# A change to a kernel

A Trainium2 kernel in raw Bass. Each change is traced through the code before it is run; then its result is given, and at the end why.

## The inputs

From the reference program:

~~~python
D_MODEL = 1024
BATCH = 1
SEQ = 512
DEPTH = 2
N_MIXERS = 2
HEAD_DIM = 64
V_DIM = 2 * HEAD_DIM
N_HEADS = D_MODEL // V_DIM
QK_WIDTH = N_HEADS * 2 * HEAD_DIM
V_WIDTH = N_HEADS * V_DIM
ROT_DIM = HEAD_DIM // 4
ROPE_THETA = 500000.0
Q_BLOCK = 128
CONV_WIDTH = 3
CONV_DIM = D_MODEL
D_FF = 4 * D_MODEL
EPS = 1e-6
N_ATTN = (DEPTH + 1) // 2
N_CONV = DEPTH // 2
N_A_LAYERS = DEPTH // 2
N_B_LAYERS = DEPTH - N_A_LAYERS
DN_ALPHA = (2 * DEPTH) ** 0.25
DN_BETA = (8 * DEPTH) ** -0.25
SSD_EXPAND = 2
SSD_D_INNER = SSD_EXPAND * D_MODEL
SSD_HEAD_DIM = 64
SSD_N_HEADS = SSD_D_INNER // SSD_HEAD_DIM
SSD_N_GROUPS = 8
SSD_HEADS_PER_GROUP = SSD_N_HEADS // SSD_N_GROUPS
SSD_D_STATE = 128
SSD_CONV = 4
SSD_CHUNK = 128
SSD_GN = SSD_N_GROUPS * SSD_D_STATE
SSD_CONV_DIM = SSD_D_INNER + 2 * SSD_GN
SSD_IN_DIM = 2 * SSD_D_INNER + 2 * SSD_GN + SSD_N_HEADS
SSD_DT_MIN = 0.001
SSD_DT_MAX = 0.1
MLA_N_HEADS = D_MODEL // 128
MLA_Q_RANK = 384
MLA_KV_RANK = 256
MLA_NOPE = 128
def setup_inputs(seed=0):
    out = dict(first_inputs(seed))
    for name, value in second_inputs(seed + 1).items():
        if name != "x":
            out[name + "_2"] = value
    return out
def setup_inputs(seed=0):
    import zlib
    import numpy as np
    out = dict(_drawn_inputs(seed))
    spreads = {}
    factors = {'attn_lambda_q2': 8.0,
     'norm_mlp_post': 3.092,
     'ssd_conv_b_2': 8.0,
     'ssd_D_2': 8.0,
     'ssd_norm_g_2': 8.0,
     'kv_norm_g_2': 8.0,
     'kv_up_k_2': 3.083,
     'q_down_proj_2': 2.676,
     'q_norm_g_2': 8.0,
     'q_up_proj_2': 2.731,
     'ffn_conv_b_2': 6.678}
    for name, (base, spread) in spreads.items():
        noise = np.random.default_rng([zlib.crc32(name.encode()), seed]).standard_normal(out[name].shape)
        drawn = base * np.exp(spread * noise) if base else spread * noise
        out[name] = __import__('jax').numpy.asarray(drawn.astype(out[name].dtype))
    for name, factor in factors.items():
        out[name] = (out[name] * factor).astype(out[name].dtype)
    return out
~~~

## The kernel

This version passes the check below. Parts that the changes do not touch are left out, as marked.

~~~python
import math
from contextlib import ExitStack, contextmanager
import numpy as np
import concourse.bass as bass
from concourse import mybir
F32 = mybir.dt.float32
F32R = mybir.dt.float32r
I32 = mybir.dt.int32
ACT = mybir.ActivationFunctionType
ALU = mybir.AluOpType
AX_X = mybir.AxisListType.X
P = 128
T = 512
TB = T // P
D = 1024
DT_ = D // P
# ... lines 17 to 23 left out
HALF_ROT = 8
# ... lines 25 to 36 left out
FFN_T = FFN // P
FFN_HALVES = (10, 12)
MLA_NOPE, MLA_ROPE = 128, 64
# ... lines 40 to 62 left out
class Stage:
    def __init__(self, name, iters, slabs, ring):
        self.name, self.iters, self.slabs, self.ring = name, iters, slabs, ring
        self.first = None
# ... lines 67 to 71 left out
class Slab:
    def __init__(self, slot, k, width, source, use, freed):
        self.slot, self.k, self.width, self.source, self.use, self.freed = slot, k, width, source, use, freed
def loop(eng, n, start=0):
    return range(start, n)
SECTIONS = ("attention", "mlp 0", "conv", "mlp 1", "ssd", "ffn 0", "mla", "ffn 1")
def program(nc, a, out, sections=SECTIONS):
# ... lines 79 to 83 left out
    xT = sb("xT", [P, DT_, T])
    acc = sb("acc", [P, DT_, T])
# ... lines 86 to 101 left out
    tmp = sb("tmp", [P, 6, T])
# ... lines 103 to 106 left out
    ps = ctx.enter_context(nc.psum_tensor("ps", [P, 8, T], F32))
# ... lines 108 to 112 left out
    stat4, rstd4, half4 = sm[:, 0:4], sm[:, 4:8], sm[:, 8:12]
# ... lines 114 to 120 left out
    half_mean, shift_left, shift_sq = (ln[:, 4 * k:4 * k + 4] for k in range(3))
    def new(name):
        return ctx.enter_context(nc.semaphore(name))
    class s:
# ... lines 125 to 132 left out
        pre_sq = new("pre_sq")
        pre_sum = new("pre_sum")
        pre_stat = new("pre_stat")
# ... lines 136 to 140 left out
        cross_bc = new("cross_bc")
        acc_sq = new("acc_sq")
        half_sum = new("half_sum")
        factor_done = new("factor_done")
# ... lines 145 to 155 left out
        x_new = new("x_new")
# ... lines 157 to 270 left out
    def v(name, j=0):
        if isinstance(j, int):
            return vec[:, V[name] + j:V[name] + j + 1]
        return vec[:, bass.ds(j + V[name], 1)]
# ... lines 275 to 296 left out
    for section in sections:
# ... lines 298 to 307 left out
        elif section.startswith("mlp"):
            layer = int(section[-1])
# ... lines 310 to 313 left out
        elif section.startswith("ffn"):
            layer = int(section[-1])
# ... lines 316 to 379 left out
    def load_slabs(sp, first, end, behind=None):
# ... lines 381 to 391 left out
    class Split:
        def __init__(self):
            self.hi_next = self.lo_next = 0
# ... lines 395 to 401 left out
        def lo(self, pool, end):
            while self.lo_next < min(end, len(slabs)):
# ... lines 404 to 406 left out
                pool.tensor_tensor(wl[:, slab.slot, w], stg[:, slab.slot, w], wh[:, slab.slot, w].bitcast(F32),
                                   ALU.subtract).then_inc(s.lo_done, 1)
# ... lines 409 to 418 left out
    def wait_product(eng, st, pos, i):
        eng.wait_ge(s.multiplied, st.at(pos, i) + 1)
# ... lines 421 to 452 left out
    def tally(name, n):
        tallies[name] = tallies.get(name, 0) + n
        return tallies[name] - n
    class Dense:
        def __init__(self, st, xh, xl, parts, ready, kind, gather=None, from_parts=False, tail=0):
            self.gather, self.from_parts, self.tail = gather, from_parts, tail
            self.shift = gather == "sums"
            self.st, self.xh, self.xl, self.parts, self.ready, self.kind = st, xh, xl, parts, ready, kind
            self.tiles = len(st.slabs) // parts
            self.ring = 4 if tail else min(self.tiles, 4)
            self.bank = 4 if parts > 1 or (self.tiles > 4 and not tail) else 0
            self.full = DT_ - tail
            self.before = acc_before[0]
            acc_before[0] += self.full
            if self.shift:
                self.f0, self.sh0 = next_tally("gathered"), tally("shifted", DT_)
                self.v0 = {x: tally(x, n) for x, n in (("cross_stat", 3), ("cross_var", 3), ("cross_bc", 5))}
                self.sum_bank = 3 if parts > 1 else 7
            self.g0 = tally("sq_sum", self.full + 1 + 2 * tail) if gather else 0
            self.sq0 = tally("acc_sq", self.full + 2 * tail) if gather else 0
# ... lines 473 to 509 left out
        def tensor(self, pe):
            st = self.st
            for n, i, t in self.order()[self.early:]:
# ... lines 513 to 515 left out
                for q in range(self.parts):
                    pos = t * self.parts + q
                    multiply(pe, st, pos, i, ps[:, self.bank_of(n), :], self.xh, self.xl, x0, first=q == 0,
                             last=q == self.parts - 1, ready=self.between(pe, n, x0), j0=self.rows.get(n, 0))
# ... lines 520 to 548 left out
        def shift_spread(self, pe):
# ... lines 550 to 553 left out
            end.then_inc(s.cross_bc, 1)
        def shift_mean(self, dve):
# ... lines 556 to 558 left out
            dve.wait_ge(s.cross_bc, self.v0["cross_bc"] + 1)
        def shifts(self):
            return (2, 3, 4, 5, 0, 1, 6, 7) if self.ahead else (2, 0, 1, 3, 4, 5, 6, 7)
        def shift_tile(self, dve, n):
            shift = ps[:, self.sum_bank, :]
# ... lines 564 to 568 left out
        def wait_shift(self, eng, n):
            eng.wait_ge(s.shifted, self.sh0 + self.shifts().index(n) + 1)
# ... lines 571 to 657 left out
        def evict(self, dve, n, po, cols=slice(0, T)):
# ... lines 659 to 666 left out
        def vector(self, dve):
# ... lines 668 to 672 left out
            for j, i, t in self.order():
# ... lines 674 to 683 left out
                if self.gather:
                    dve.wait_ge(s.acc_sq, j + (self.sq0 + 1))
                    src = tmp[:, 4 + j % 2, :]
                    dve.wait_ge(s.sq_sum, j + (SEED + self.g0 + 1))
                    dve.tensor_tensor(gather, gather, src, ALU.add).then_inc(s.sq_sum, 1)
# ... lines 689 to 692 left out
        def done(self, eng, j):
            eng.wait_ge(s.acc_done, SEED + self.before + j + 1)
    tiles_before = [0]
    hidden_before = [0]
    class Up:
        def __init__(self, st, h, norm):
            self.norm = norm
            self.st, self.h, self.tiles = st, h, 4
            self.before = tiles_before[0]
            tiles_before[0] += self.tiles * st.iters
            self.hid = hidden_before[0]
            hidden_before[0] += self.tiles * st.iters
            self.sq = squares_before[0]
            squares_before[0] += self.tiles * st.iters
# ... lines 707 to 718 left out
        def scalar(self, act):
            for i in loop(act, self.st.iters):
                for t in range(4):
# ... lines 722 to 728 left out
                    act.activation(tile(bh, 4 * i + t), tmp[:, 2 + t % 2, :], ACT.Copy).then_inc(s.hid_hi, 1)
        def vector(self, dve):
            for i in loop(dve, self.st.iters):
                for t in range(4):
# ... lines 733 to 736 left out
                    dve.tensor_tensor(tile(bl, 4 * i + t), tmp[:, 2 + t % 2, :],
                                      tile(bh, 4 * i + t).bitcast(F32), ALU.subtract).then_inc(s.hid_lo, 1)
# ... lines 739 to 749 left out
    def half_columns(half):
        return slice(half * T // 2, (half + 1) * T // 2)
    class Reduction:
# ... lines 753 to 755 left out
        def __init__(self, n, width, eps, bank, bank_in=7, squares=None):
            self.bank_in = bank_in
            self.n, self.scale, self.eps, self.bank = n, 1.0 / width, eps, bank
            self.r, self.s0, self.p = Reduction.count, Reduction.stats, Reduction.pows
            self.q0 = Reduction.sq
            Reduction.count += 1
            Reduction.stats += n
            Reduction.pows += 1
            Reduction.sq += squares or n
        sq = 0
        def square(self, act, j, src, to):
            act.wait_ge(s.stat_used, SEED + self.s0 + j - 1)
            act.activation(tmp[:, to, :], src, ACT.Square).then_inc(s.stat_in, 1)
        def stat(self, pe, j):
            pe.wait_ge(s.stat_in, self.q0 + j + 1)
            src = tmp[:, 4 + j % 2, :]
# ... lines 772 to 779 left out
        def gpsimd(self, pool):
            pool.wait_ge(s.var_done, self.r + 1)
            pool.tensor_tensor(rstd4, stat4, half4, ALU.pow).then_inc(s.rstd_done, 1)
        def ready(self, eng):
            eng.wait_ge(s.bc_done, self.r + 1)
    class Deferred:
        def __init__(self, gain, layer):
            self.gain, self.layer = gain, layer
            self.h = tally("h", 2 * DT_)
            self.p0, self.a0 = tally("pre_sq", DT_), tally("pre_sum", DT_)
            self.s0 = tally("pre_stat", 1)
            self.f = tally("factor", 2)
        def square(self, act, j):
            if j > 1:
                act.wait_ge(s.pre_sum, self.a0 + j - 1)
            act.activation(tmp[:, 4 + j % 2, :], xT[:, j, :], ACT.Square).then_inc(s.pre_sq, 1)
        def add_up(self, pool, j):
            pool.wait_ge(s.pre_sq, self.p0 + j + 1)
            if j == 0:
                pool.tensor_copy(gather, tmp[:, 4, :]).then_inc(s.pre_sum, 1)
            else:
                pool.wait_ge(s.pre_sum, self.a0 + j)
                pool.tensor_tensor(gather, gather, tmp[:, 4 + j % 2, :], ALU.add).then_inc(s.pre_sum, 1)
        def stat(self, pe):
            pe.wait_ge(s.pre_sum, self.a0 + DT_)
# ... lines 805 to 807 left out
            end.then_inc(s.pre_stat, 1)
        def vector(self, dve):
            dve.wait_ge(s.pre_stat, self.s0 + 1)
            dve.tensor_scalar(r_two, ps[:, 7, 0:4], 1.0 / D, EPS, ALU.mult, ALU.add).then_inc(s.factor_done, 1)
            dve.wait_ge(s.factor_done, self.f + 1)
            dve.scalar_tensor_tensor(r_four, r_two, EPS, r_two, ALU.mult, ALU.mult).then_inc(s.factor_done, 1)
        def wait_factor(self, eng):
            eng.wait_ge(s.factor_done, self.f + 2)
        def ready(self, pe, k):
            pe.wait_ge(s.h_lo, self.h + k + 1)
    class DeferredSpread:
        def __init__(self, gain, layer):
            self.gain, self.layer = gain, layer
            self.red = Reduction(DT_ + 1, D, EPS, 7, bank_in=5, squares=DT_)
            self.h = tally("h", 2 * DT_)
        def ready(self, pe, k):
            pe.wait_ge(s.h_lo, self.h + k + 1)
    class Plain:
        gain = None
        def __init__(self):
            self.h = tally("h", 2 * DT_)
        def ready(self, pe, k):
            pe.wait_ge(s.h_lo, self.h + k + 1)
    class PreNorm:
        BANK = 4
        def __init__(self, gain, layer):
            self.gain, self.layer = gain, layer
            self.h = tally("h", DT_)
            self.g0, self.sq0 = tally("sq_sum", DT_ + 1), tally("acc_sq", DT_)
            self.v0 = {x: tally(x, 1) for x in ("cross_stat", "cross_var", "cross_rstd", "cross_bc")}
        def g(self, j):
            return v(self.gain, self.layer * DT_ + j)
        def scalar(self, act):
            split.hi(act, 1)
            act.wait_ge(s.vec_in, 16)
            for j in range(DT_):
                x_loaded(act, j)
                act.activation(hh[:, j, :], xT[:, j, :], ACT.Copy, scale=self.g(j)).then_inc(s.h_hi, 1)
                if j % 4 == 3:
                    split.hi(act, 2 + j // 4)
            for j in range(DT_):
                act.wait_ge(s.sq_sum, SEED + self.g0 + j)
                act.activation(ps[:, j % 2, :], xT[:, j, :], ACT.Square).then_inc(s.acc_sq, 1)
# ... lines 851 to 854 left out
        def vector(self, dve):
# ... lines 856 to 858 left out
            for j in range(DT_):
                dve.wait_ge(s.h_hi, self.h + j + 1)
                dve.scalar_tensor_tensor(hl[:, j, :], xT[:, j, :], self.g(j), hh[:, j, :].bitcast(F32), ALU.mult,
                                         ALU.subtract).then_inc(s.h_lo, 1)
# ... lines 863 to 876 left out
        def spread(self, pe):
# ... lines 878 to 880 left out
            end.then_inc(s.cross_bc, 1)
        def tables(self, dve):
            dve.wait_ge(s.cross_bc, self.v0["cross_bc"] + 1)
# ... lines 884 to 888 left out
        def gpsimd(self, pool):
            split.lo(pool, 3)
            pool.wait_ge(s.cross_var, self.v0["cross_var"] + 1)
            pool.tensor_tensor(rstd4, stat4, half4, ALU.pow).then_inc(s.cross_rstd, 1)
        def ready(self, pe, k):
            pe.wait_ge(s.h_lo, self.h + k + 1)
    class Crossing:
        STAT, SPREAD = (5, 9)
        def __init__(self, gain, layer, dense, then):
            self.gain, self.layer, self.dense, self.then = gain, layer, dense, then
            self.next = None
            d = dense
            self.tail = list(range(DT_ - d.tail, DT_))
            self.split_at = d.st.end
            if d.parts > 1:
                self.bank = {(0, 7): 7, (1, 7): 4}
                self.scratch = 6
            else:
                self.bank = {(0, 6): 4, (0, 7): 5, (1, 6): 6, (1, 7): 7}
                self.scratch = 4
            n = 2 * d.tail
            self.m0, self.e0 = tally("tail_mm", d.tail), tally("tail_acc", n)
# ... lines 911 to 916 stand in the diff
            d = self.dense
            st, cols = d.st, half_columns(half)
            for n in self.tail:
                i, t = n // d.tiles, n % d.tiles
                po = ps[:, self.bank[half, n], cols]
                self.bank_free(pe, half, n)
                x0 = 0
                for q in range(d.parts):
# ... lines 925 to 927 left out
                    for j in range(slab.k):
                        w = slice(j * slab.width, (j + 1) * slab.width)
                        end = product(pe, po, wh[:, slab.slot, w], wl[:, slab.slot, w], d.xh[:, x0 + j, cols],
                                      d.xl[:, x0 + j, cols], x0 + j == 0, q == d.parts - 1 and j == slab.k - 1)
# ... lines 932 to 938 left out
        def bank_free(self, pe, half, n):
# ... lines 940 to 942 left out
            if d.shift and d.parts == 1 and not d.ahead:
# ... lines 944 to 946 left out
        def head_products(self, pe, half):
            parts = self.next.head(pe)
            cols = half_columns(half)
# ... lines 950 to 967 left out
        def tensor(self, pe):
# ... lines 969 to 978 left out
            if not self.next:
# ... lines 980 to 991 left out
        def tail_square(self, act, half, n):
            bank, cols, k = self.bank[half, n], half_columns(half), self.number(half, n)
            act.wait_ge(s.tail_acc, self.e0 + k + 1)
            act.activation(ps[:, bank, cols], acc[:, n, cols], ACT.Square).then_inc(s.acc_sq, 1)
        def scalar(self, act):
            split.hi(act, self.split_at + self.ahead())
            for n in self.tail:
# ... lines 999 to 1011 stand in the diff
        def ahead(self):
            return self.next.ahead if self.next else 0
        def tail_out(self, dve, half, n):
            d, k = self.dense, self.number(half, n)
            if half == 0:
# ... lines 1017 to 1019 left out
            cols = half_columns(half)
            d.evict(dve, n, ps[:, self.bank[half, n], cols], cols).then_inc(s.tail_acc, 1)
        def tail_sum(self, dve, half, n):
            k, cols = self.number(half, n), half_columns(half)
            dve.wait_ge(s.acc_sq, self.q0 + k + 1)
            dve.wait_ge(s.sq_sum, self.a0 + k)
            room = self.squares[:, cols]
            dve.tensor_tensor(room, room, ps[:, self.bank[half, n], cols], ALU.add).then_inc(s.sq_sum, 1)
        def vector(self, dve):
            for n in self.tail:
                self.tail_out(dve, 0, n)
                self.tail_sum(dve, 0, n)
            self.variance(dve, 0)
            for j in range(self.early_firsts):
                self.first(dve, 0, j)
# ... lines 1035 to 1041 stand in the diff
                        self.first_low(dve)
# ... lines 1043 to 1049 stand in the diff
                        self.tail_out(dve, 1, DT_ - 1)
                    if half == 0 and j == total:
                        self.tail_sum(dve, 1, DT_ - 1)
                    if half == 0 and j == factor:
                        self.variance(dve, 1)
        early_firsts = 0
        def spread_mean(self, pe, half):
            pass
        def power(self, pool, half):
            b = slice(2 * half, 2 * half + 2)
            pool.wait_ge(s.cross_var, self.v1 + half + 1)
            pool.tensor_tensor(rstd4[:, b], stat4[:, b], half4[:, b], ALU.pow).then_inc(s.cross_rstd, 1)
        def low(self, eng, half, j):
            cols = half_columns(half)
            eng.wait_ge(s.h_hi, self.then.h + half * DT_ + j + 1)
            eng.tensor_tensor(hl[:, j, cols], self.source(j)[:, cols], hh[:, j, cols].bitcast(F32),
                              ALU.subtract).then_inc(s.h_lo, 1)
        def gpsimd(self, pool):
            if self.dense.ahead:
                split.lo(pool, self.split_at + self.ahead() - 1)
                self.power(pool, 0)
                split.lo(pool, self.split_at + self.ahead())
            else:
# ... lines 1073 to 1079 stand in the diff
                self.low(pool, 0, j)
                if j == 3:
                    self.power(pool, 1)
            split.lo(pool, self.split_at + self.ahead() + 1)
            for j in range(DT_):
                self.low(pool, 1, j)
            split.lo(pool, self.split_at + self.ahead() + self.next.more)
        def done(self, eng, j, half=1):
            eng.wait_ge(s.x_new, self.x + half * DT_ + j + 1)
    class SquareCrossing(Crossing):
        squares = gather
        def __init__(self, gain, layer, dense, then, factor=None):
            super().__init__(gain, layer, dense, then())
            self.factor = factor
            self.s1, self.v1, self.b1 = tally("cross_stat", 2), tally("cross_var", 2), tally("cross_bc", 2)
            self.n = tally("norm", 2 * DT_)
# ... lines 1096 to 1102 left out
        def spread(self, pe, half):
# ... lines 1104 to 1107 left out
            end.then_inc(s.cross_bc, 1)
        def source(self, j):
            return acc[:, j, :] if self.then.gain else xT[:, j, :]
        def high(self, act, half, j):
            cols = half_columns(half)
            act.wait_ge(s.x_new, self.x + half * DT_ + j + 1)
            if self.then.gain:
                g = v(self.then.gain, self.then.layer * DT_ + j)
                if half == 0 and j == 0:
                    act.activation(hh[:, j, cols], xT[:, j, cols], ACT.Copy, scale=g).then_inc(s.h_hi, 1)
                    return
                act.activation(hh[:, j, cols], xT[:, j, cols], ACT.Copy, scale=g)
                act.activation(acc[:, j, cols], xT[:, j, cols], ACT.Copy, scale=g).then_inc(s.h_hi, 1)
            else:
                act.activation(hh[:, j, cols], xT[:, j, cols], ACT.Copy).then_inc(s.h_hi, 1)
        def first_value(self, dve):
            pass
        def first_low(self, dve):
# ... lines 1126 to 1128 left out
            cols = half_columns(0)
            dve.wait_ge(s.h_hi, self.then.h + 1)
            dve.scalar_tensor_tensor(hl[:, 0, cols], xT[:, 0, cols], v(self.then.gain, self.then.layer * DT_),
                                     hh[:, 0, cols].bitcast(F32), ALU.mult, ALU.subtract).then_inc(s.h_lo, 1)
        def variance(self, dve, half):
# ... lines 1134 to 1136 left out
            if self.factor:
                self.factor.wait_factor(dve)
# ... lines 1139 to 1142 left out
        def first(self, dve, half, j):
            cols = half_columns(half)
            if j == 0:
                dve.wait_ge(s.cross_bc, self.b1 + half + 1)
            room = ps[:, self.scratch, 256 * (j % 2):256 * (j % 2) + 256]
            dve.scalar_tensor_tensor(room, acc[:, j, cols], v(self.gain, self.layer * DT_ + j),
                                     ps[:, self.bank[half, DT_ - 1], cols], ALU.mult, ALU.mult).then_inc(s.normed, 1)
        def second(self, dve, half, j):
            cols, k = half_columns(half), half * DT_ + j
            room = ps[:, self.scratch, 256 * (j % 2):256 * (j % 2) + 256]
            dve.wait_ge(s.normed, self.n + k + 1)
            dve.tensor_tensor(xT[:, j, cols], xT[:, j, cols], room, ALU.add).then_inc(s.x_new, 1)
    class LayerCrossing(Crossing):
        squares = gather2
        def __init__(self, gain, bias, layer, dense, last=False):
            super().__init__(gain, layer, dense, None if last else Plain())
            self.bias = bias
            self.s1, self.v1, self.b1 = (dense.v0[x] + 1 for x in ("cross_stat", "cross_var", "cross_bc"))
            self.n, self.c0 = tally("norm", 2 * DT_), tally("shifted", 2 * DT_)
            self.l0 = tally("ln_small", 4)
            self.f1 = dense.f0 + dense.summed()
            if dense.ahead:
# ... lines 1165 to 1170 stand in the diff
                pe.wait_ge(s.shifted, self.dense.sh0 + DT_)
        def stat(self, pe, half):
            n0 = half * T // 2
            parts = [(gather, 0)] + [(acc[:, n, :], 0) for n in range(self.dense.summed(), DT_)] + [(gather2, 2)]
            pe.wait_ge(s.gathered, self.f1)
            if half and self.dense.parts == 1:
                pe.wait_ge(s.sq_sum, self.a0 + self.number(1, DT_ - 2) + 1)
            for k, (src, to) in enumerate(parts):
                if k == 1:
                    pe.wait_ge(s.tail_acc, self.e0 + self.number(half, DT_ - 1) + 1)
                if src is gather2:
                    pe.wait_ge(s.sq_sum, self.a0 + self.number(half, DT_ - 1) + 1)
                for b in range(2):
                    c = n0 + b * P
                    end = pe.matmul(self.sums(half, to + b), src[:, c:c + P], ones[:, 0:1],
# ... lines 1186 to 1188 left out
        def spread_half(self, pe, half, src, to):
            for b in range(2):
                c = 2 * half + b
                end = pe.transpose(to[:, b * P:(b + 1) * P], src[:, c:c + 1].to_broadcast([P, P]), ident)
            return end
        def mean(self, half):
            bank = self.bank[half, DT_ - 1] if half else 5 if self.dense.parts > 1 else self.bank[0, DT_ - 2]
            return ps[:, bank, half_columns(1 - half)]
        def rstd(self, half):
            return ps[:, self.bank[half, DT_ - 1], half_columns(half)]
# ... lines 1199 to 1214 stand in the diff
                act.activation(hh[:, j, cols], acc[:, j, cols], ACT.Identity, bias=b, scale=g).then_inc(s.h_hi, 1)
                if k == 0:
                    return
            act.activation(xT[:, j, cols], acc[:, j, cols], ACT.Identity, bias=b, scale=g).then_inc(s.x_new, 1)
        def first_value(self, dve):
            cols = half_columns(0)
            g, b = v(self.gain, self.layer * DT_), v(self.bias, self.layer * DT_)
            dve.wait_ge(s.normed, self.n + 1)
            dve.tensor_scalar(xT[:, 0, cols], acc[:, 0, cols], g, b, ALU.mult, ALU.add).then_inc(s.x_new, 1)
        def first_low(self, dve):
            self.low(dve, 0, 0)
        def low(self, eng, half, j):
            self.done(eng, j, half)
            super().low(eng, half, j)
        def variance(self, dve, half):
            dve.wait_ge(s.cross_stat, self.s1 + half + 1)
            b = slice(2 * half, 2 * half + 2)
            dve.tensor_scalar(shift_left[:, b], self.sums(half, 0, 2), 1.0 / D, None, ALU.mult)\
                .then_inc(s.ln_small, 1)
            dve.wait_ge(s.ln_small, self.l0 + 2 * half + 1)
            dve.scalar_tensor_tensor(shift_sq[:, b], self.sums(half, 0, 2), 1.0 / D, shift_left[:, b], ALU.mult,
                                     ALU.mult).then_inc(s.ln_small, 1)
            dve.wait_ge(s.ln_small, self.l0 + 2 * half + 2)
            dve.scalar_tensor_tensor(stat4[:, b], self.sums(half, 2, 2), 1.0 / D, shift_sq[:, b], ALU.mult,
# ... lines 1239 to 1252 stand in the diff
    SCORED = {3: (1, 2), 2: (5, 6), 0: (5, 6), 1: (8, 8)}
    MAXED = {3: 1, 2: 3, 0: 3, 1: 4}
    SCORE = {(c, 3): (c, 0) for c in range(2)} | {(c, 2): (2 + c, 0) for c in range(2)}
    SCORE |= {(c, 0): (2 + c, 384) for c in range(2)} | {(c, 1): (4, 256 * c) for c in range(2)}
    def score_place(h, c, b):
        return (6, 0) if (c, b) == (1, 1) and 0 < h < HEADS - 1 else SCORE[c, b]
    POFF = {0: 0, 1: 128, 2: 384, 3: 768}
    def attended(eng_transpose, src, done):
        for kt in (0, 1, 3, 2):
            bank, off = TRI[kt]
            for b in range(kt, TB):
                end = eng_transpose(ps[:, bank, off + (b - kt) * P:off + (b - kt + 1) * P],
                                    src[:, POFF[b] + kt * P:POFF[b] + (kt + 1) * P], ident)
            if kt != 1:
                end.then_inc(done, 1)
    class DiffAttention:
# ... lines 1269 to 1272 left out
        def __init__(self, st, h):
            self.st, self.h = st, h
# ... lines 1275 to 1328 left out
        def rotate(self, sp, h, c):
# ... lines 1330 to 1334 left out
            for base in (0, 64):
                for half in range(2):
                    to, src = (slice(base + x * HALF_ROT, base + (x + 1) * HALF_ROT) for x in (half, 1 - half))
                    sp.dma_start(tmp[to, 3 + c, :], tmp[src, c, :]).then_inc(s.rotated[c], 16)
# ... lines 1339 to 1349 left out
        def tensor(self, pe):
# ... lines 1351 to 1355 left out
            for c in range(3):
                multiply(pe, self.st, c, 0, ps[:, 5 + c, :], hh, hl, 0,
                         ready=(lambda j: self.h.ready(pe, j), None, norm)[c])
# ... lines 1359 to 1398 left out
        def exps(self, act, h):
            for n, b in enumerate(ORDER):
                act.wait_ge(s.negmax, 4 * h + MAXED[b])
                for c in range(2):
                    bank, off = score_place(h, c, b)
                    w = (b + 1) * P
                    act.activation(self.prob[c][:, POFF[b]:POFF[b] + w], ps[:, bank, off:off + w], ACT.Exp,
                                   bias=nm[:, 2 * n + c:2 * n + c + 1], scale=64 ** -0.5,
                                   accum_out=den[:, 2 * n + c:2 * n + c + 1]).then_inc(s.exp_done, 1)
        def raw(self, act, h, c, more=True):
            wait_product(act, self.st, c, h)
            act.activation(tmp[:, c, :], ps[:, 5 + c, :], ACT.Copy).then_inc(s.raw_done, 1)
            if more:
                hi_after(act, self.st, c, h)
        def probs_hi(self, act, h):
            for b in range(3):
                act.wait_ge(s.at_done, 3 * h + b + 1)
                act.activation(bh[:, self.A_ + b, 0:TRI_W[b]], ps[:, b, 0:TRI_W[b]], ACT.Copy).then_inc(s.at_hi, 1)
# ... lines 1417 to 1421 left out
        def qk_hi(self, act, h):
            act.wait_ge(s.rope_done, 6 * h + 3)
            act.activation(bh[:, self.Q_, :], tmp[:, 0, :], ACT.Copy).then_inc(s.qk_hi, 1)
            act.wait_ge(s.rope_done, 6 * h + 6)
            act.activation(bh[:, self.K_, :], tmp[:, 1, :], ACT.Copy).then_inc(s.qk_hi, 1)
        def v_hi(self, act, h):
            act.wait_ge(s.vt_done, h + 1)
            act.wait_ge(s.cross_rstd, 1)
            for b in range(TB):
                k = slice(b * P, (b + 1) * P)
                act.activation(bh[:, self.V_, k], ps[:, 7, k], ACT.Copy, scale=rstd4[:, b:b + 1]).then_inc(s.v_hi, 1)
        def out_hi(self, act, h):
            act.wait_ge(s.ot_done, h + 1)
            act.activation(tile(bh, h), ps[:, 7, :], ACT.Copy, scale=subg).then_inc(s.ot_hi, 1)
# ... lines 1436 to 1487 left out
        def probs_lo(self, dve, h):
            for b in range(3):
                dve.wait_ge(s.at_hi, 3 * h + b + 1)
                w = slice(0, TRI_W[b])
                dve.tensor_tensor(bl[:, self.A_ + b, w], ps[:, b, w], bh[:, self.A_ + b, w].bitcast(F32),
                                  ALU.subtract).then_inc(s.at_lo, 1)
# ... lines 1494 to 1508 left out
        def qk_lo(self, dve, h):
            dve.wait_ge(s.qk_hi, 2 * h + 1)
            dve.tensor_tensor(bl[:, self.Q_, :], tmp[:, 0, :], bh[:, self.Q_, :].bitcast(F32),
                              ALU.subtract).then_inc(s.qk_lo, 1)
            dve.wait_ge(s.qk_hi, 2 * h + 2)
            dve.tensor_tensor(bl[:, self.K_, :], tmp[:, 1, :], bh[:, self.K_, :].bitcast(F32),
                              ALU.subtract).then_inc(s.qk_lo, 1)
        def v_low(self, dve, h):
            dve.wait_ge(s.v_hi, TB * h + TB)
            for b in range(TB):
                k = slice(b * P, (b + 1) * P)
                dve.scalar_tensor_tensor(bl[:, self.V_, k], ps[:, 7, k], rstd4[:, b:b + 1],
                                         bh[:, self.V_, k].bitcast(F32), ALU.mult, ALU.subtract).then_inc(s.v_lo, 1)
        def out_lo(self, dve, h):
            dve.wait_ge(s.ot_hi, h + 1)
            dve.scalar_tensor_tensor(tile(bl, h), ps[:, 7, :], subg, tile(bh, h).bitcast(F32),
                                     ALU.mult, ALU.subtract).then_inc(s.ot_lo, 1)
# ... lines 1526 to 1559 left out
        def ready(self, pe, k):
            pe.wait_ge(s.ot_lo, SEED + k + 1)
    class ShortConv:
        r, r_squared = cb[:, 0, :], cb[:, 1, :]
        def __init__(self, st, h):
            self.st, self.h = st, h
            self.hid = hidden_before[0]
            hidden_before[0] += DT_
# ... lines 1568 to 1584 left out
        def scalar(self, act):
            for j in range(DT_):
                act.wait_ge(s.stat_used, SEED + self.h.red.s0 + j - 1)
                act.activation(ps[:, 6 + j % 2, :], xT[:, j, :], ACT.Square).then_inc(s.stat_in, 1)
            for i in loop(act, 4):
                for u in range(2):
                    if i == 0 and u == 0:
                        split.hi(act, self.st.at(2, 1))
                        self.h.red.ready(act)
                        act.activation(self.r, ps[:, 7, :], ACT.Copy).then_inc(s.conv_factor, 1)
                        act.activation(self.r_squared, ps[:, 7, :], ACT.Square).then_inc(s.conv_factor, 1)
                    act.wait_ge(s.conv_u, 2 * i + (SEED + u + 1))
                    act.activation(tmp[:, 3 * u + 2, :], tmp[:, 3 * u + 1, :], ACT.Copy,
                                   scale=v("conv_w", 16 + 2 * i + u)).then_inc(s.conv_scaled, 1)
                    hi_after(act, self.st, 3 * u + 1, i)
                    act.wait_ge(s.gated, 2 * i + (SEED + u + 1))
                    act.activation(tile(bh, 2 * i + u), tmp[:, 3 * u, :], ACT.Copy).then_inc(s.hid_hi, 1)
# ... lines 1602 to 1622 left out
        def vector(self, dve):
# ... lines 1624 to 1626 left out
            for i in loop(dve, 4):
                for u in range(2):
# ... lines 1629 to 1647 left out
                    dve.tensor_tensor(tile(bl, 2 * i + u), t0, tile(bh, 2 * i + u).bitcast(F32),
                                      ALU.subtract).then_inc(s.hid_lo, 1)
# ... lines 1650 to 1652 left out
    class GatedUp:
        def __init__(self, st, layer, tile0, h):
            self.fresh = tile0 == 0
            self.st, self.w0, self.b0, self.h = st, layer * 3 * 2 * FFN_T + tile0, layer * 2 * FFN_T + tile0, h
            self.before = tally("ffn_bank", 4 * st.iters)
            self.n = tally("ffn_tiles", 2 * st.iters)
            self.hid = hidden_before[0]
            hidden_before[0] += 2 * st.iters
# ... lines 1661 to 1674 left out
        def scalar(self, act):
            for i in loop(act, self.st.iters):
                for u in range(2):
                    act.wait_ge(s.hid_lo, 2 * i + (self.hid + u - 1))
                    for n in range(2):
                        wait_product(act, self.st, 2 * u + n, i)
                        act.activation(tmp[:, 3 * u + n, :], ps[:, 2 * u + n, :], ACT.Identity,
                                       bias=v("ffn_b", 2 * i + (self.b0 + n * FFN_T + u)),
                                       scale=self.taps(n, 2, i, u)).then_inc(s.ffn_scaled, 1)
                        hi_after(act, self.st, 2 * u + n, i)
                    act.wait_ge(s.conv_read, 4 * i + (SEED + self.before + 2 * u + 1))
                    act.activation(tmp[:, 3 * u + 2, :], tmp[:, 3 * u, :], ACT.Tanh, scale=0.5).then_inc(s.ffn_gate, 1)
                    act.wait_ge(s.ffn_hidden, 2 * i + (self.n + u + 1))
                    act.activation(tile(bh, 2 * i + u), tmp[:, 3 * u + 1, :], ACT.Copy).then_inc(s.hid_hi, 1)
        def vector(self, dve):
            for i in loop(dve, self.st.iters):
                for u in range(2):
# ... lines 1692 to 1705 left out
                    dve.tensor_tensor(tile(bl, 2 * i + u), value, tile(bh, 2 * i + u).bitcast(F32),
                                      ALU.subtract).then_inc(s.hid_lo, 1)
        def gpsimd(self, pool):
            lo_stage(pool, self.st)
    class Latents:
# ... lines 1711 to 1713 left out
        scale = (MLA_NOPE + MLA_ROPE) ** -0.5
        q_scale = oss
        def __init__(self, st, h):
            self.st, self.h = st, h
            self.kv = Reduction(2, KV_RANK, EPS, 6)
            self.q = Reduction(3, Q_RANK, EPS, 6)
            self.v0 = {x: tally(x, 2) for x in ("cross_var", "cross_rstd")}
            self.b0 = tally("cross_bc", 1)
# ... lines 1722 to 1742 left out
        def spread(self, pe):
# ... lines 1744 to 1746 left out
            end.then_inc(s.cross_bc, 1)
# ... lines 1748 to 1864 left out
    class LatentAttention:
# ... lines 1866 to 1871 left out
        scale = (MLA_NOPE + MLA_ROPE) ** -0.5
        def __init__(self, st, lat):
            self.st, self.lat = st, lat
# ... lines 1875 to 1981 left out
        def exps(self, act, h):
            for n, b in enumerate((3, 2, 0, 1)):
# ... lines 1984 to 1986 left out
                act.activation(self.prob[:, POFF[b]:POFF[b] + w], ps[:, bank, off:off + w], ACT.Exp,
                               bias=nm[:, n:n + 1], scale=Latents.q_scale[:, b:b + 1],
# ... lines 1989 to 2007 left out
        def value_views(self):
            for n, bank in enumerate(self.V_BANK):
                for e in range(2):
                    src = ps[:, bank, :].rearrange("p (b e c) -> p b e c", b=2, e=2)[:, :, e, :]
# ... lines 2012 to 2113 left out
        def ready(self, pe, k):
# ... lines 2115 to 2117 left out
    class StepSizes:
        def __init__(self, st, ssd):
            self.st, self.ssd = st, ssd
# ... lines 2121 to 2198 left out
    class Ssd:
# ... lines 2200 to 2206 left out
        def __init__(self, st, half, steps, before):
            self.before = before
            self.st, self.g0, self.i0, self.steps = st, GROUPS // 2 * half, half, steps
        def bank_of(self, i, pos):
            return (4, 6, 7)[pos - 3] if i + self.g0 == 0 and pos > 2 else pos % 3
        def project(self, pe, i, pos, ready=None):
# ... lines 2213 to 2329 left out
        def scaled(self, act, i, n):
# ... lines 2331 to 2338 left out
            act.activation(tmp[:, 1 + n, :], ps[:, self.bank_of(i, n), :], ACT.Identity, bias=self.conv_col(i, n, 4),
                           scale=self.conv_col(i, n, 3)).then_inc(s.sc_scaled, 1)
# ... lines 2341 to 2348 left out
        def bc_high(self, act, i, n):
# ... lines 2350 to 2352 left out
            act.activation(bh[:, self.B_ + n, :], tmp[:, 1 + n, :], ACT.Copy).then_inc(s.bc_hi, 1)
# ... lines 2354 to 2361 left out
        def x_copy(self, act, i):
            for c in range(2):
                act.wait_ge(s.x_nat, 2 * (i + self.g0) + c + 1)
                act.activation(self.x_turned[:, c, :], ps[:, 3 + c, :], ACT.Copy).then_inc(s.x_copied, 1)
        def head_exps(self, act, j, k):
# ... lines 2367 to 2369 left out
            for r in range(TB):
# ... lines 2371 to 2373 left out
                act.activation(e, e, ACT.Exp, bias=neg_cum[:, c:c + 1]).then_inc(s.e_done, 1)
        def y_copy(self, act, i, p):
# ... lines 2376 to 2378 left out
            act.activation(self.y[p], ps[:, 6, :], ACT.Copy).then_inc(s.y_copied, 1)
# ... lines 2380 to 2389 left out
        def y_high(self, act, i):
            for p in range(2):
                act.wait_ge(s.y_norm, 2 * (i + self.g0) + p + 1)
                act.activation(tile(bh, 2 * i + p), self.y[p], ACT.Copy).then_inc(s.y_hi, 1)
# ... lines 2394 to 2462 left out
        def mask_sums(self, eng, j, pair):
            eng.wait_ge(s.decay_in[pair], 32 * (j + 1))
            for k in (2 * pair, 2 * pair + 1):
                flat = self.decay[k].rearrange("p a t -> p (a t)")
                for blocks in (self.decay[k][:, 0:2, 0:P], flat[:, 896:1152].rearrange("p (a t) -> p a t", a=2)):
                    eng.tensor_tensor(blocks, blocks, causal, ALU.add).then_inc(s.e_arg, 1)
# ... lines 2469 to 2494 left out
        def bc_low(self, dve, i, n):
            dve.wait_ge(s.bc_hi, 2 * (i + self.g0) + n + 1)
            dve.tensor_tensor(bl[:, self.B_ + n, :], tmp[:, 1 + n, :], bh[:, self.B_ + n, :].bitcast(F32),
                              ALU.subtract).then_inc(s.bc_lo, 1)
# ... lines 2499 to 2528 left out
        def y_low(self, dve, i):
            j = i + self.g0
            for p in range(2):
                dve.wait_ge(s.y_hi, 2 * j + p + 1)
                dve.tensor_tensor(tile(bl, 2 * i + p), self.y[p], tile(bh, 2 * i + p).bitcast(F32),
                                  ALU.subtract).then_inc(s.y_lo, 1)
# ... lines 2535 to 2613 left out
        def ready(self, pe, k):
            pe.wait_ge(s.y_lo, SEED + 2 * self.g0 + k + 1)
    class Start:
        def __init__(self, norm):
            self.norm = norm
# ... lines 2619 to 2639 left out
        def vector(self, dve):
# ... lines 2641 to 2657 left out
            dve.scalar_tensor_tensor(lam, self.norm.attention.lam_exp, -LAMBDA_INIT, lam2[:, 0:1],
                                     ALU.add, ALU.subtract).then_inc(s.lam_done, 1)
            dve.wait_ge(s.lam_done, 5)
        def scalar(self, act):
            self.norm.scalar(act)
        def tensor(self, pe):
            pass
        def gpsimd(self, pool):
            self.norm.gpsimd(pool)
            split.lo(pool, lead(stream[0]))
# ... lines 2668 to 2680 stand in the diff
    def add(step):
        steps.append(step)
        return step
    x, h, d = None, None, None
    for n, section in enumerate(sections):
        last = n == len(sections) - 1
        following = "" if last else sections[n + 1]
# ... lines 2688 to 2693 left out
        if section == "attention":
# ... lines 2695 to 2697 left out
            d = att.out = add(Dense(st_o, bh, bl, 1, att.ready, "copy", "squares", tail=2))
            d.begin(2, (5, 6, 3, 0, 1, 2))
            crossing = add(SquareCrossing("mix_post", 0, d, next_input))
            x, h = crossing.done, crossing.then
        elif section == "conv":
            hid = hidden_before[0]
            crossing.next = add(ShortConv(st_conv, h))
            d = add(Dense(st_cout, bh, bl, 1, hidden_ready(hid), "copy", "squares", tail=2))
            crossing = add(SquareCrossing("mix_post", 1, d, next_input))
            x, h = crossing.done, crossing.then
        elif section.startswith("mlp"):
            layer = int(section[-1])
# ... lines 2710 to 2718 left out
            crossing = add(SquareCrossing("mlp_post", layer, d, next_input, factor=norm))
            x, h = crossing.done, crossing.then
        elif section.startswith("ffn"):
            layer = int(section[-1])
            for half in range(2):
                up, down = st_ffn[layer, half]
                hid = hidden_before[0]
                first = add(GatedUp(up, layer, half * FFN_HALVES[0], h))
                if half == 0:
                    crossing.next = first
                kind = ("residual",) if half == 0 else ("add", "sums", False, 1)
                d = add(Dense(down, bh, bl, 2, hidden_ready(hid), *kind))
            h = crossing = add(LayerCrossing("ln_ffn_g", "ln_ffn_b", layer, d, last=last))
            x = h.done
        elif section == "mla":
            crossing.next = add(Latents(st_lat, h))
            lat = add(LatentAttention(st_mla, crossing.next))
            d = lat.out = add(Dense(st_mo, bh, bl, 1, lat.ready, "residual", "sums", tail=2))
            d.begin(2, (4, 7, 0, 1, 2, 3))
            h = crossing = add(LayerCrossing("ln_mix_g", "ln_mix_b", 1, d))
            x = h.done
        elif section == "ssd":
            sizes = add(StepSizes(st_dt, st_ssd[0][0]))
            crossing.next = sizes
            for half in range(2):
                ssd = add(Ssd(st_ssd[half][0], half, sizes, d))
                kind = ("residual", None, True) if half == 0 else ("add", "sums", False, 2)
                d = ssd.out = add(Dense(st_ssd[half][1], bh, bl, 1, ssd.ready, *kind))
# ... lines 2747 to 2753 stand in the diff
            steps[0].sync(sp)
            def behind(sp, n):
                h, c = divmod(n - RING - att.st.first, 3)
                if 0 <= h < HEADS and c < 2:
                    att.rotate(sp, h, c)
                if slabs[n].freed == st_ssd[0][0].at(4, 0):
# ... lines 2760 to 2768 left out
            steps[-1].sync(sp)
        @block.gpsimd
        def _(pool):
# ... lines 2772 to 2774 left out
            for step in steps[:-1]:
                step.gpsimd(pool)
        @block.scalar
        def _(act):
            for step in steps[:-1]:
# ... lines 2780 to 2842 left out
        for half in range(2):
# ... lines 2844 to 2864 left out
~~~

## The check

Each version is built for the chip and then run in the instruction-level simulator with its race detector on. The run must end, and the outputs must be finite and agree with the reference within bounds. A version can fail by a data race, a semaphore race, a deadlock, NaN or inf, wrong values, a read of memory that it has not written, or a refusal by the build. The simulator fills memory that was never written with NaN and refuses most reads of bytes that still belong to an earlier tile. The race detector takes semaphore waits and drains, with what follows from them, as order. Queue order serves between TensorE's matmuls and transposes, except in the row-tile case below; on another engine it does not order a compute instruction's write after an earlier compute instruction's read, whatever the distance. It also counts as data races, when nothing orders them, two engines on one PSUM bank and 32-partition quadrant, reads included; two matmuls from different row tiles of one tiling mode into one bank and quadrant; and two Pool instructions in which different Q7 cores both read or both write the same 16 partitions, the cores being counted from each operand's start partition. A wait on an engine's compute instruction covers its earlier compute instructions. Most reads of SBUF or PSUM bytes last written under another tensor's name are refused, padding included.

## Change 1, to the kernel above

~~~diff
--- before.py
+++ after.py
@@ -911,6 +911,7 @@
             self.q0, self.a0 = d.sq0 + d.full, SEED + d.g0 + d.full + 1
             self.r0 = tally("cross_rstd", 2)
             self.x = tally("x", 2 * DT_)
+            self.own = DT_
         def number(self, half, n):
             return half * len(self.tail) + n - self.tail[0]
         def tail_products(self, pe, half):
@@ -999,13 +1000,15 @@
                 self.tail_square(act, 0, n)
             for n in self.tail[:-1]:
                 self.tail_square(act, 1, n)
-            for j in range(DT_):
+            for j in range(self.own):
+                if not self.next:
+                    self.copy_factors(act, j)
                 self.high(act, 0, j)
                 if j == (1 if self.next else 0):
                     self.tail_square(act, 1, DT_ - 1)
             if self.next:
                 split.hi(act, self.split_at + self.ahead() + 1)
-            for j in range(DT_):
+            for j in range(self.own):
                 self.high(act, 1, j)
             if self.next:
                 split.hi(act, self.split_at + self.ahead() + self.next.more)
@@ -1035,7 +1038,7 @@
             for n in self.tail[:-1]:
                 self.tail_out(dve, 1, n)
             for half in range(2):
-                for j in range(DT_):
+                for j in range(self.own):
                     if half or j >= self.early_firsts:
                         self.first(dve, half, j)
                     if half == 0 and j == 1 and self.next:
@@ -1043,7 +1046,7 @@
                     self.second(dve, half, j)
                     if half == 0 and j == 0 and self.next:
                         self.first_value(dve)
-                    out, total, factor = (1, 2, 5) if self.next else (0, 1, 3)
+                    out, total, factor = (1, 2, 5) if self.next else (0, 1, 2)
                     if half == 0 and j == out:
                         for n in self.tail[:-1]:
                             self.tail_sum(dve, 1, n)
@@ -1073,7 +1076,7 @@
                 split.lo(pool, self.split_at + self.ahead())
                 self.power(pool, 0)
             if not self.next:
-                self.power(pool, 1)
+                self.last_tiles(pool)
                 return
             pool.wait_ge(s.h_lo, self.then.h + 1)
             for j in range(1, DT_):
@@ -1165,6 +1168,11 @@
                 self.STAT, self.SPREAD = 11, 15
             tally("gathered", dense.summed())
             self.h = 0 if last else self.then.h
+            if last:
+                self.own = DT_ - 2
+                tally("cross_bc", 4)
+                self.copied, self.sub0, self.mul0, self.out0 = (tally(x, 4) for x in ("factor", "pre_stat",
+                                                                                      "pre_sum", "pre_sq"))
         def bank_free(self, pe, half, n):
             super().bank_free(pe, half, n)
             if self.dense.parts == 1 and (half, n) == (1, DT_ - 1):
@@ -1199,16 +1207,67 @@
         def spread_mean(self, pe, half):
             pe.wait_ge(s.ln_small, self.l0 + 2 * half + 1)
             self.spread_half(pe, half, shift_left, self.mean(half)).then_inc(s.cross_bc, 1)
+            self.spread_again(pe, half, 0, shift_left)
         def spread(self, pe, half):
             pe.wait_ge(s.cross_rstd, self.r0 + half + 1)
             self.spread_half(pe, half, rstd4, self.rstd(half)).then_inc(s.cross_bc, 1)
+            self.spread_again(pe, half, 1, rstd4)
         def sums(self, half, first, count=1):
             bank, at = 6 if self.dense.parts > 1 else self.bank[1, DT_ - 2] if half else 0, T // 2 + 4 * half + first
             return ps[:, bank, at:at + count]
+        def second_spread(self, n):
+            return ps[:, 2, half_columns(n)]
+        def spread_again(self, pe, half, n, src):
+            if not self.next:
+                if half:
+                    pe.wait_ge(s.factor_done, self.copied + n + 1)
+                self.spread_half(pe, half, src, self.second_spread(n)).then_inc(s.cross_bc, 1)
+        def copy_of(self, half, n):
+            return tmp[:, half, half_columns(n)]
+        def copy_factors(self, act, j):
+            def copy(half, n, ready):
+                act.wait_ge(s.cross_bc, self.b1 + ready)
+                act.activation(self.copy_of(half, n), self.second_spread(n), ACT.Copy).then_inc(s.factor_done, 1)
+            if j == 0:
+                copy(0, 0, 2)
+                copy(0, 1, 4)
+            if j == 4:
+                copy(1, 0, 6)
+            if j == 5:
+                copy(1, 1, 8)
+        def last_tiles(self, pool):
+            def shift(half, k):
+                m = acc[:, self.own + k, half_columns(half)]
+                pool.wait_ge(s.factor_done, self.copied + 2 * half + 1)
+                pool.tensor_tensor(m, m, self.copy_of(half, 0), ALU.subtract).then_inc(s.pre_stat, 1)
+            def scale(half, k):
+                j, cols = self.own + k, half_columns(half)
+                m = acc[:, j, cols]
+                pool.wait_ge(s.factor_done, self.copied + 2 * half + 2)
+                pool.wait_ge(s.pre_stat, self.sub0 + 2 * half + k + 1)
+                pool.tensor_tensor(m, m, self.copy_of(half, 1), ALU.mult).then_inc(s.pre_sum, 1)
+                pool.wait_ge(s.pre_sum, self.mul0 + 2 * half + k + 1)
+                g, b = v(self.gain, self.layer * DT_ + j), v(self.bias, self.layer * DT_ + j)
+                pool.tensor_scalar(xT[:, j, cols], m, g, b, ALU.mult, ALU.add).then_inc(s.pre_sq, 1)
+            shift(0, 0)
+            shift(0, 1)
+            scale(0, 0)
+            self.power(pool, 1)
+            scale(0, 1)
+            shift(1, 0)
+            shift(1, 1)
+            scale(1, 0)
+            scale(1, 1)
+        LAST_ORDER = (0, 1, 2, 6, 3, 4, 5, 7)
+        def last_done(self, eng, j, half):
+            if j < self.own:
+                eng.wait_ge(s.x_new, self.x + half * self.own + j + 1)
+            else:
+                eng.wait_ge(s.pre_sq, self.out0 + 2 * half + j - self.own + 1)
         def source(self, j):
             return xT[:, j, :]
         def high(self, act, half, j):
-            cols, k = half_columns(half), half * DT_ + j
+            cols, k = half_columns(half), half * self.own + j
             act.wait_ge(s.normed, self.n + k + 1)
             g, b = v(self.gain, self.layer * DT_ + j), v(self.bias, self.layer * DT_ + j)
             if self.next:
@@ -1239,14 +1298,14 @@
                                      ALU.subtract).then_inc(s.cross_var, 1)
         def first(self, dve, half, j):
             if j == 0:
-                dve.wait_ge(s.cross_bc, self.b1 + (4 if half else 1))
+                dve.wait_ge(s.cross_bc, self.b1 + ((4 if self.next else 7) if half else 1))
             m = acc[:, j, half_columns(half)]
             dve.tensor_tensor(m, m, self.mean(half), ALU.subtract).then_inc(s.shifted, 1)
         def second(self, dve, half, j):
-            k = half * DT_ + j
+            k = half * self.own + j
             m = acc[:, j, half_columns(half)]
             if j == 0:
-                dve.wait_ge(s.cross_bc, self.b1 + 2 * half + 2)
+                dve.wait_ge(s.cross_bc, self.b1 + (2 * half + 2 if self.next else 4 * half + 3))
             dve.wait_ge(s.shifted, self.c0 + k + 1)
             dve.tensor_tensor(m, m, self.rstd(half), ALU.mult).then_inc(s.normed, 1)
     ORDER = (3, 2, 0, 1)
@@ -2668,13 +2727,13 @@
     def x_loaded(eng, j):
         eng.wait_ge(s.x_in[j // 2], 16)
     class Finish:
-        def __init__(self, waits):
-            self.waits = waits
+        def __init__(self, crossing):
+            self.crossing = crossing
         def sync(self, sp):
             for half in range(2):
                 cols = half_columns(half)
-                for j in range(DT_):
-                    self.waits(sp, j, half)
+                for j in self.crossing.LAST_ORDER:
+                    self.crossing.last_done(sp, j, half)
                     sp.dma_start(out[j * P:(j + 1) * P, cols], xT[:, j, cols]).then_inc(s.out_done, 16)
             sp.wait_ge(s.out_done, 16 * 2 * DT_)
     steps = []
@@ -2747,7 +2806,7 @@
                 d.begin(3, ((3, 4, 5, 6, 3, 4, 5, 6), (0, 1, 2, 3, 4, 5))[half], half == 1)
             h = crossing = add(LayerCrossing("ln_mix_g", "ln_mix_b", 0, d))
             x = h.done
-    steps.append(Finish(x))
+    steps.append(Finish(crossing))
     with nc.Block() as block:
         @block.sync
         def _(sp):
~~~

### Trace

1. The hunks, in order.
   - `Crossing.__init__`: `self.own = DT_`, a tile count.
   - `Crossing.scalar`: loops run over `self.own`. Without `next`, `copy_factors(act, j)` precedes each half-0 `high`.
   - `Crossing.vector`: loops over `own`, and `factor` goes from 3 to 2 for the last crossing.
   - `Crossing.gpsimd`: `power(pool, 1)` becomes `last_tiles(pool)`.
   - `LayerCrossing.__init__`: with `last`, `own = 6` and tallies of 4 on `cross_bc`, `factor`, `pre_stat`, `pre_sum`, `pre_sq`.
   - New helpers: `spread_again` (PE into PSUM bank 2), `copy_factors` (ACT from bank 2 to `tmp[:,0]` and `tmp[:,1]`), `last_tiles` (Pool on `acc` and `xT` tiles 6 and 7), `last_done`.
   - `high`, `first`, `second`: index `k` uses `own`; the `cross_bc` targets are renumbered.
   - `Finish`: takes the crossing and follows `LAST_ORDER`.

2. Shape of the last crossing. The last section is "ffn 1", whose second `Dense` has `("add", "sums", False, 1)` and `parts` 2. So `tail` = [7], `self.bank = {(0, 7): 7, (1, 7): 4}`, sums lie in bank 6, `mean(0)` in bank 5, `rstd(0)` in bank 7, and `mean(1)` and `rstd(1)` both in bank 4. `sum_bank` is 3. `self.next` stays None.

3. `cross_bc` numbering. Per half, `spread_mean` gives +1 and its `spread_again` +1; `spread` gives +1 and its `spread_again` +1. From `b1`: mean(0)=1, again=2, rstd(0)=3, again=4, mean(1)=5, again=6, rstd(1)=7, again=8. The body of `tensor` is left out, but the consumers fix mean before rstd in half 0 (`first` waits 1, `second` formerly 2). New targets: `first` 1 and 7, `second` 3 and 4*1+3=7, copies 2, 4, 6, 8. Each target names the right event. `first(1)` waiting 7 also keeps DVE off bank 4 until PE has written `rstd(1)`, so that count closes.

4. Is bank 2 free at its first new write? Its last user is `GatedUp`, through `ps[:, 2 * u + n, :]` with u=1, n=0. The down products wait for `hidden_ready`, which follows those reads, and the statistics follow the products. `Dense` with parts 2 starts at bank 4. Nothing printed writes bank 2 later, so the old contents give no conflict.

5. Bank 2 between PE and ACT, half 0. `second_spread(n)` is `ps[:, 2, half_columns(n)]`: n=0 gives columns 0:256, n=1 gives columns 256:512, both in the one 2 KiB bank and over all four quadrants.
   PE: transposes into columns 0:256 raise `cross_bc` to b1+2. Then `spread(0)` executes `pe.wait_ge(s.cross_rstd, self.r0 + half + 1)`, spreads rstd into bank 7, and `spread_again(pe, 0, 1, rstd4)` writes bank 2, columns 256:512.
   ACT: `copy(0, 0, 2)` waits b1+2 and reads bank 2, columns 0:256.
   Does anything make the second PE write wait for that read? The only such wait is `if half: pe.wait_ge(s.factor_done, ...)`, skipped at half 0.

6. Could an indirect chain order them? `cross_rstd` at r0+1 comes from Pool `power(0)`, which waits `cross_var`, from DVE `variance(0)`, which waits `cross_stat` and `ln_small`. None of these waits for an ACT instruction at or after `copy(0,0)`. DVE calls `variance(dve, 0)` before its first `first`, after the half-0 tail sum, whose `tail_square(0,7)` precedes the copy on ACT.
   Could a left-out PE wait between the two spreads supply it? ACT's next increment after `copy(0,0)`'s own `factor_done` is `copy(0,1)`, which waits b1+4, itself raised by the write in question. Of ACT's own increments only `factor_done` at copied+1 could serve, and the unchanged left-out lines knew nothing of that use. The reverse order is not enforced either: ACT waits 2, not 4.

7. Do disjoint columns save it? The Trainium skill's PSUM page says two engines on one bank and 32-partition quadrant collide even at disjoint columns. The check counts that pair as a data race. ACT read and PE write are therefore unordered on bank 2, and the suspicion stands.

8. Half 1, n=0: `spread_again(1,0)` waits copied+1 only. Can `copy(0,1)` still be reading bank 2? `spread_mean(1)` needs `ln_small` from `variance(1)`, after `tail_sum(1,7)`, which waits `acc_sq` from `tail_square(1,7)`, issued on ACT after both half-0 copies. A wait on an engine's compute instruction covers its earlier compute instructions, so this pair is ordered.

9. Half 1, n=1: PE waits copied+2, already met by the half-0 copies, and writes columns 256:512. ACT `copy(1,0)` at j=4 waits b1+6 and reads columns 0:256. For order PE would need copied+3. `power(1)` on Pool sits behind `scale(0,0)`, which needs only copied+2. So the same unordered pair occurs again.

10. Deadlock? ACT j=0 waits b1+4, which needs `power(0)`, independent of ACT's later work. `tail_square(1,7)` then runs. DVE `variance(1)` follows at j=2. `copy(1,0)` at j=4 waits 6, and `copy(1,1)` at j=5 waits 8, behind `power(1)`; Pool reaches that after `shift(0,0)`, `shift(0,1)`, `scale(0,0)`, all served by half-0 copies and by `tail_out(1,7)` no later than DVE j=0. No cycle appears.

11. Pool's tiles. `shift(half,k)` raises `pre_stat` in the order (0,0),(0,1),(1,0),(1,1), matching `sub0 + 2*half + k + 1`; `pre_sum` and `pre_sq` rise in the same order. `acc` tiles 6 and 7 of a half are overwritten only after that half's mean spread, which follows its `stat` reads. Pool operands are all SBUF: `acc`, `tmp`, `vec`, `xT`. The PSUM copy goes through ACT, which the skill allows to read PSUM.

12. `Finish`: j<6 waits `x + 6*half + j + 1`, at most 12, and DVE/ACT produce 12 with `own`=6. Tiles 6 and 7 wait `pre_sq` at out0+1 to out0+4. All 16 stores are issued, matching `16 * 2 * DT_`.

13. Weighing: counts, ends and operands hold. The fault is PE writing bank 2 in `spread_again(0,1)` while ACT's `copy(0,0)` reads the same bank with no order, repeated in half 1. Nothing printed orders the pair on any schedule, so a race report is the forecast.

Verdict before the run: it fails with a data race (chance of passing: 7 in 100).

### Result

The version failed with a data race.

~~~text
PsumBankConflict: PSUM bank conflict (core 0): PE WRITE(ps) and the earlier Activation READ(ps) both use PSUM bank 2, partitions 0-31, and nothing orders them: the earlier instruction is Activation instruction #1701 and engine PE is only synchronized with Activation instructions through #1700.
Prior Instruction I-6013 : ACT Activation wait:S[cross_bc]>=28 out=[dt.float32@tmp_set:[[3072, 128], [1, 256]]] in=[dt.float32@ps_set+1024:[[4096, 128], [1, 256]], 0, 1, 0] func=ActivationFunctionType.Copy  update:S[factor_done]++1
Current Instruction I-24041 :  PE Matmult out=[dt.float32@ps_set+1280:[[4096, 128], [1, 128]]] in=[dt.float32@con_set:[[512, 128], [1, 128]], dt.float32@sm_set+4:[[64, 128], [0, 128]]] start_tensor_calc=True stop_tensor_calc=True is_transpose=True tile_size=(128, 128) tile_position=(0, 0) 
~~~

## Trying a fix

Step 5 found it. `S[cross_bc]>=28` is b1+2, `copy(0, 0, 2)` reading bank 2 at `ps_set+1024`; the Matmult at `ps_set+1280`, source `sm_set+4` (`rstd4`), is `spread_again(pe, 0, 1, rstd4)`. Step 9's repeat needs copied+3, also mended here.

~~~diff
--- before.py
+++ after.py
@@ -1220,6 +1220,5 @@
         def spread_again(self, pe, half, n, src):
             if not self.next:
-                if half:
-                    pe.wait_ge(s.factor_done, self.copied + n + 1)
+                pe.wait_ge(s.factor_done, self.copied + 2 * half + n)
                 self.spread_half(pe, half, src, self.second_spread(n)).then_inc(s.cross_bc, 1)
         def copy_of(self, half, n):
~~~

Spread number 2*half+n now waits for that many copies, so each bank 2 write follows every earlier ACT read. The new waits should not deadlock: copied+1 needs b1+2, already raised, and copied+3 needs b1+6 plus half-0 `high` calls, which need no later PE work. Counts are unchanged. The remaining risk is a fault that this early stop hid, in the Pool tiles or in left-out lines. Chance of passing: 85 in 100.

The patched version passed the check.

The run confirms that the patched version passes the check; it was not run on a chip. The patch cures the fault and keeps the change whole. It gives up letting PE write a bank 2 spread while ACT still copies the previous one. The copied+2 wait covers a pair that step 8 found ordered already, and the copied+0 wait guards no copy. No run tested the half-1 waits alone.

## Why change 1 failed

The deciding rule is in the check and the Trainium skill's PSUM page: two engines on one bank and 32-partition quadrant conflict, even at disjoint columns. Before the change these steps put nothing in bank 2: PE spread each factor once, into banks 5, 7 and 4, and DVE read it there.

If the accesses overlap in time a chip is harmed too: the skill reports `PSUM_COLLISION`, with colliding reads mostly returning wrong data (this kernel: not run).

The trace in hindsight. Steps 5 to 7 decided it, with the very pair in the message.

Step 10 errs in a reason: Pool's half-0 work is "served by half-0 copies and by `tail_out(1,7)`". `shift(0, k)` and `scale(0, 0)` touch only `half_columns(0)` of `acc`, while `tail_out(1,7)` evicts the other columns, so they need nothing from it. The absence of a cycle is unaffected.

Step 4 rests partly on left-out lines, `hidden_ready` and `bank_of`.

Step 9's second pair, `copy(1,0)` against the half-1 rstd spread, is not in the message. In the patched version the wait for copied+3 orders it. That version's pass also settles the doubt over deadlock and counts in the shared lines.

To carry over. When a change lets two different engines use the same PSUM scratch, check order by bank and quadrant rather than by column, reads included: a second write into other columns of a bank must be ordered with another engine's read of the first ones, in the first round too, or go to another bank or quadrant.
